# A change to a kernel

A Trainium2 kernel in raw Bass. Each change is traced through the code before it is run; then its result is given, and at the end why.

## The inputs

From the reference program:

~~~python
D_MODEL = 2048
BATCH = 1
SEQ = 256
DEPTH = 1
DEC_BATCH = 8
DEC_SEQ = 8
PAST_LEN = 2048
PAGE_SIZE = 128
HEAD_DIM = 64
ATTN_WIDTH = D_MODEL // 2
N_HEADS_A = ATTN_WIDTH // HEAD_DIM
N_KV_HEADS = 4
GQA = N_HEADS_A // N_KV_HEADS
KV_WIDTH = N_KV_HEADS * HEAD_DIM
CMP_BLOCK = 32
CMP_STRIDE = 16
SEL_BLOCK = 64
SEL_TOPK = 16
WINDOW = 512
SEL_Q_BLOCK = 32
WIN_Q_BLOCK = 128
NUM_BUCKETS = 32
MAX_DISTANCE = 128
SSM_WIDTH = D_MODEL // 4
SSM_GROUP = 16
SSM_GROUPS = SSM_WIDTH // SSM_GROUP
SSM_STATE = 64
GMLP_WIDTH = D_MODEL // 4
GMLP_GROUPS = 4
GMLP_GROUP_DIM = GMLP_WIDTH // GMLP_GROUPS
CHUNK = 128
MIX_WIDTH = ATTN_WIDTH + SSM_WIDTH + GMLP_WIDTH
IN_SPLITS = (ATTN_WIDTH, 6 * KV_WIDTH, 3 * N_HEADS_A, SSM_WIDTH, GMLP_WIDTH, GMLP_WIDTH)
IN_WIDTH = ATTN_WIDTH + 6 * KV_WIDTH + 3 * N_HEADS_A + SSM_WIDTH + 2 * GMLP_WIDTH
MOE_GROUPS = 4
EXPERTS_PER_GROUP = 4
N_EXPERTS = MOE_GROUPS * EXPERTS_PER_GROUP
INNER_TOP_K = 2
D_EXPERT = D_MODEL // 4
EPS = 1e-6
~~~

The reference program's inputs, by name, type and shape:

~~~text
x_prompt: float32 [1, 256, 2048]
x_sample: float32 [8, 8, 2048]
cache_kv_cmp: float32 [160, 1, 128, 4, 2, 64]
cache_kv_sel: float32 [160, 1, 128, 4, 2, 64]
cache_kv_win: float32 [8, 1, 512, 4, 2, 64]
state_ssm_re: float32 [8, 1, 32, 64]
state_ssm_im: float32 [8, 1, 32, 64]
page_table: int32 [8, 16]
rel_bias: float32 [32, 16]
norm_mix: float32 [1, 2048]
w_in: float32 [1, 2048, 4144]
qk_norm: float32 [1, 4, 64]
cmp_pos: float32 [1, 2, 32, 64]
cmp_w1: float32 [1, 2, 2048, 64]
cmp_w2: float32 [1, 2, 64, 64]
ssm_a_re: float32 [1, 32, 64]
ssm_a_im: float32 [1, 32, 64]
ssm_log_dt: float32 [1, 32]
ssm_b_re: float32 [1, 32, 64, 16]
ssm_b_im: float32 [1, 32, 64, 16]
ssm_c_re: float32 [1, 32, 16, 64]
ssm_c_im: float32 [1, 32, 16, 64]
ssm_d: float32 [1, 512]
ssm_glu_w: float32 [1, 512, 512]
ssm_glu_b: float32 [1, 512]
gmlp_norm: float32 [1, 512]
gmlp_ws: float32 [1, 4, 128, 128]
gmlp_bs: float32 [1, 4, 128]
out_norm: float32 [1, 2048]
w_out: float32 [1, 2048, 2048]
norm_ffn: float32 [1, 2048]
router_group_w: float32 [1, 2048, 4]
router_group_b: float32 [1, 4]
router_expert_w: float32 [1, 4, 2048, 4]
router_expert_b: float32 [1, 4, 4]
expert_w1: float32 [1, 16, 2048, 512]
expert_w3: float32 [1, 16, 2048, 512]
expert_w2: float32 [1, 16, 512, 2048]
~~~

## The kernel

This version passes the check below. Parts that the changes do not touch are left out, as marked.

~~~python
from contextlib import ExitStack
import numpy as np
import concourse.bass as bass
from concourse import mybir
F32 = mybir.dt.float32
F32R = mybir.dt.float32r
I32 = mybir.dt.int32
ALU = mybir.AluOpType
ACT = mybir.ActivationFunctionType
AX_X = mybir.AxisListType.X
P = 128
D = 2048
# ... lines 13 to 15 left out
T = SEQ + NTS
ROWS = (P, P, NTS)
# ... lines 18 to 38 left out
HALF = 64
NEXP = 16
# ... lines 41 to 97 left out
def view(ap, *dims):
    return bass.AP(ap.tensor, ap.offset, [list(ap.ap[0])] + [list(d) for d in dims])
def dram(ap, offset, *dims):
    return bass.AP(ap.tensor, offset, [list(d) for d in dims])
# ... lines 102 to 108 left out
    def wait(self, n=None):
# ... lines 110 to 122 left out
def split_turned_act(act, jobs, tmp, sems, high_T):
    turned, stored, high, low = sems
    for n, (t, k0) in enumerate(jobs):
        act.wait_ge(stored, n + 1)
        split_high(act.copy, high_T[:, k0:k0 + 4, t * P:t * P + ROWS[t]], tmp[n % 2][:, :, :ROWS[t]]).then_inc(high, 1)
# ... lines 128 to 145 left out
def phase_norm_in(nc, m, io):
    with ExitStack() as ctx:
# ... lines 148 to 154 left out
        tps = ctx.enter_context(nc.psum_tensor("norm_tps", [P, 4, 512], F32))
        const_in, feat_in, gain_in = m.sem("const_in"), m.sem("feat_in"), m.sem("gain_in")
        x_in = [m.sem(f"x_in{t}") for t in range(3)]
        eps_set, feat_turned, feat_ready = m.sem("eps_set"), m.sem("feat_turned"), m.sem("feat_ready")
        rms_ready, rstd_ready, h_ready = m.sem("rms_ready"), m.sem("rstd_ready"), m.sem("h_ready")
# ... lines 160 to 168 left out
        def _(sp):
            for t in range(3):
                src = dram(io["x_prompt"], t * P * D, (D, P), (1, D)) if t < 2 else dram(io["x_sample"], 0, (D, NTS), (1, D))
                sp.dma_start(x[:ROWS[t], t, :], src).then_inc(x_in[t], 16)
# ... lines 173 to 187 left out
        def _(dve):
# ... lines 189 to 195 left out
            for t in range(3):
# ... lines 197 to 200 left out
                dve.tensor_scalar(h[:r, t, :], x[:r, t, :], rstd[:r, t:t + 1], None, ALU.mult).then_inc(h_ready, 1)
# ... lines 202 to 205 left out
        def _(act):
            act.wait_ge(eps_set, 2)
            for t in range(3):
                r = ROWS[t]
                act.wait_ge(x_in[t], 16)
# ... lines 211 to 217 left out
        def _(pe):
# ... lines 219 to 226 left out
            for n in range(12):
                t, q = divmod(n, 4)
                r = ROWS[t]
                pe.wait_ge(h_ready, t + 1)
# ... lines 231 to 240 left out
        self.slots, self.highs, self.lows, self.landed = slots, highs, lows, landed
        self.high, self.low, self.used = m.sem(name + "_w_high"), m.sem(name + "_w_low"), m.sem(name + "_w_used")
def load_piece(sp, matrix, width, slots, landed, chunk, q):
    src = matrix[0, q * 512:(q + 1) * 512, bass.ds(chunk * width, width)]
    sp.dma_start(slots[q][:], src.rearrange("(k p) n -> p k n", p=P)).then_inc(landed[q], 16)
# ... lines 246 to 295 left out
def stream_act(act, z, copy_out):
    def split(i, n):
        act.wait_ge(z.landed[n % 4], i * 32 + (n // 4 + 1) * 16)
        act.wait_ge(z.used, i * 8 + (n + 1))
        split_high(act.copy, z.highs[n % 4][:], z.slots[n % 4][:]).then_inc(z.high, 1)
# ... lines 301 to 307 left out
def phase_project(nc, m, io):
    with ExitStack() as ctx:
# ... lines 310 to 329 left out
        def _(dve):
            def copy_out(i, c):
# ... lines 332 to 336 left out
                dve.tensor_tensor(m.proj[:NTS, 2, bass.ds((2 * i + c) * PCH, PCH)], acc[c][2][:NTS, :PCH], second[c][:], ALU.add).then_inc(free_v, 1)
# ... lines 338 to 340 left out
        def _(act):
            def copy_out(i, c):
                act.wait_ge(z.used, i * 8 + (4 * c + 8))
                act.copy(second[c][:], acc[c][2][NTS:, :PCH]).then_inc(free_a, 1)
# ... lines 345 to 354 left out
def compress_weights(sp, m, io):
# ... lines 356 to 360 left out
    sp.dma_start(m.w2[:], dram(io["cmp_w2"], 0, (HD, P), (1, HD))).then_inc(m.cmp_w_in, 16)
# ... lines 362 to 368 left out
        self.tiles = 8 if s < NB else 1
# ... lines 370 to 384 left out
def phase_compress(nc, m, io):
    kv_flat = NKV * 2 * HD
    with ExitStack() as ctx:
        sb = lambda n, sh: ctx.enter_context(nc.sbuf_tensor(n, sh, F32))
        psm = lambda n, sh: ctx.enter_context(nc.psum_tensor(n, sh, F32))
# ... lines 390 to 395 left out
        n_ = lambda n: m.sem("cmp_" + n)
# ... lines 397 to 428 left out
        def _(pe):
# ... lines 430 to 472 left out
            def key_sums(s, q):
                pe.wait_ge(squared, s + 1)
                pe.matmul(kps[:, :2 * q.blocks], m.const("half_ones"), ksq[:, :2 * q.blocks], start=True, stop=True).then_inc(sum_made, 1)
# ... lines 476 to 502 left out
        def store_turned(eng, copy, q, kv, me, sem):
            for g in range(q.tiles):
                n = q.first[kv] + g
                if n % 2 == me:
                    eng.wait_ge(turned, n + 1)
                    copy(xT[:, g * 512:(g + 1) * 512], tps[:, n % 4, :]).then_inc(sem, 1)
        def store_heads(eng, copy, q, t, me, sem):
            for g in range(4):
                n = q.heads + g
                if n % 2 == me:
                    eng.wait_ge(turned, n + 1)
                    copy(m.qkT[:, 3 * g:3 * g + 3, t * P:t * P + ROWS[t]], view(tps[:, n % 4, :], (P, 3), (1, ROWS[t]))).then_inc(sem, 1)
# ... lines 515 to 588 left out
        def _(act):
            def move_half(s, q, kv):
# ... lines 591 to 593 left out
                act.copy(late[rows[kv], :NKV * q.hb], zps[late_rows[kv], kv, :NKV * q.hb]).then_inc(moved, 1)
# ... lines 595 to 599 left out
            def values(s, q):
                act.wait_ge(made, s + 1)
                act.copy(q.vc, vps[:q.blocks, :KVW]).then_inc(v_stored, 1)
# ... lines 603 to 637 left out
def load_sample_rows(eng, m, io, half, b, kv, wrows, wsem, rows, sem, turned=None, free=None):
    src = io["cache_kv_win"][bass.ds(b, 1)].rearrange("b l (t p) h k d -> k t p (b l h) d", p=P)[kv]
    if free is not None:
        eng.wait_ge(turned, free - 6)
    for t in range(half, 4, 2):
        eng.dma_start(view(wrows[:, t, :], (HD, NKV), (1, HD)), src[t]).then_inc(wsem[half], 16)
    for j in range(half, NPG, 2):
        if free is not None and j // 2 % 2 == 0 and j > 1:
            eng.wait_ge(turned, free - 6 + j // 4 * 2)
# ... lines 647 to 649 left out
def phase_prompt_attention(nc, m, io):
    steps = [(t, h) for t in range(2) for h in range(NKV)]
    kv_flat = NKV * 2 * HD
    with ExitStack() as ctx:
        sb = lambda n, sh: ctx.enter_context(nc.sbuf_tensor(n, sh, F32))
# ... lines 655 to 661 left out
        S = ctx.enter_context(nc.psum_tensor("pa_S", [P, 4, 512], F32))
        X = ctx.enter_context(nc.psum_tensor("pa_X", [P, 512], F32))
        tps = ctx.enter_context(nc.psum_tensor("pa_tps", [P, 2, 512], F32))
        O = ctx.enter_context(nc.psum_tensor("pa_O", [P, 512], F32))
        bias_tri = sb("pa_bias", [P, NQ, 2 * P])
        near = sb("bias_new_keys", [P, NS])
        A, bt, t1 = sb("s5_small", [P, 16, ST]), sb("s5_b_part", [P, 2, ST, SC]), sb("s5_power_part", [P, 2, ST, CH // 2])
        n_ = lambda n: m.sem("pa_" + n)
# ... lines 670 to 715 left out
        def _(pe):
# ... lines 717 to 738 left out
            for i, (t, h) in enumerate(steps):
# ... lines 740 to 743 left out
                for j, (br, kt) in enumerate(groups(t)):
# ... lines 745 to 747 left out
                    for g in range(G):
                        if br:
                            mm = pe.transpose(tps[:, n % 2, g * P:(g + 1) * P], lg[i % 4][:, br - 1, g, kt * P:(kt + 1) * P], m.const("ident"))
                        else:
                            mm = pe.transpose(tps[:nc_, n % 2, g * P:(g + 1) * P], lc[i][:, g, :nc_], m.const("ident"))
# ... lines 753 to 758 left out
                for g in range(G):
                    pe.matmul(X[:, 256 + g * HD:256 + (g + 1) * HD], pTc[:nc_, g * P:(g + 1) * P],
# ... lines 761 to 769 left out
        def _(dve):
            v = Chain(dve, v_step)
            dve.wait_ge(tri_in, 16)
            def cmp_logits():
                dve.wait_ge(cmp_scores, 1)
                for i, (t, h) in enumerate(steps):
                    nc_ = NC_P if t else 7
                    dve.scalar_tensor_tensor(out=lc[i][:, :, :nc_], in0=view(X[:, i * 64:], (16, G), (1, nc_)), scalar=SCALE,
# ... lines 778 to 803 left out
            for i, (t, h) in enumerate(steps):
# ... lines 805 to 818 left out
                v.link(dve.tensor_tensor(view(oc[:], (HD, G), (1, HD)), view(X[:, 256:], (HD, G), (1, HD)), view(fac[:], (1, G), (0, HD)), ALU.mult))
# ... lines 820 to 830 left out
            dve.tensor_tensor(view(m.bias_new[:, 0, :], (NS, NB * NB), (1, NS)), view(m.const("own_seq"), (NS, NB * NB), (1, NS)),
# ... lines 832 to 837 left out
        def _(act):
# ... lines 839 to 850 left out
            for i, (t, h) in enumerate(steps):
                nc_ = NC_P if t else 7
                for j, (br, kt) in enumerate(groups(t)):
# ... lines 854 to 857 left out
                    if br:
                        act.copy(pT[:, (br - 1) * 2 + kt, :], tps[:, n % 2, :]).then_inc(stored, 1)
                    else:
                        act.copy(pTc[:nc_, :], tps[:nc_, n % 2, :]).then_inc(stored, 1)
# ... lines 862 to 865 left out
SA_NOW = (("w0", "a"), ("w1", "a"))
# ... lines 867 to 899 left out
def phase_sample_attention(nc, m, io):
    kv_flat = NKV * 2 * HD
    NK = PAST + NTS
    with ExitStack() as ctx:
        sb = lambda n, sh: ctx.enter_context(nc.sbuf_tensor(n, sh, F32))
# ... lines 905 to 914 left out
        psm = lambda n, sh: ctx.enter_context(nc.psum_tensor(n, sh, F32))
        tps, S, X, O = psm("sa_tps", [P, 2, 512]), psm("sa_S", [P, 4, 512]), psm("sa_X", [P, 512]), psm("sa_O", [P, 512])
        n_ = lambda n: m.sem("sa_" + n)
        k_in, v_in, wk_in, wv_in = m.row_in
        pages_used, wrows_used = n_("pages_used"), n_("wrows_used")
        q_ready, x_ready, turned, stored_v, stored_a = n_("q_ready"), n_("x_ready"), n_("turned"), n_("stored_v"), n_("stored_a")
# ... lines 921 to 925 left out
        zeroed, v_step = n_("zeroed"), n_("v_step")
# ... lines 927 to 930 left out
        def load_keys(eng, half, b, free=None):
            load_sample_rows(eng, m, io, half, b, 0, wkrows, wk_in, krows, k_in, turned, free)
# ... lines 933 to 950 left out
        def _(pe):
            I = m.const("ident")
            def turn(g, name, tiles):
                g.wait_bank(pe, stored, name)
                for c, (src, w) in enumerate(tiles):
                    mm = pe.transpose(tps[:w, g.bank(name), c * P:(c + 1) * P], src, I)
# ... lines 957 to 960 left out
            def turn_keys(b, g):
# ... lines 962 to 965 left out
                for n in range(8):
                    quad, p = divmod(n, 2)
                    turn(g, f"k{n}", [(krows[:, quad * 4 + t, p * P:(p + 1) * P], P) for t in range(4)])
            def first_logits(b, g):
                pe.wait_ge(q_ready, b + 1)
                for p in range(2):
                    pe.matmul(X[p * 64:p * 64 + 64, 256:256 + NTS], qb[:, p, :], m.qkT[:, 10 + p, 2 * P:], start=True, stop=True)
                for p in range(2):
                    mm = pe.matmul(X[p * 64:p * 64 + 64, :NC_S], qb[:, p, :], kcb[:, p * NC_S:(p + 1) * NC_S], start=True, stop=True)
                mm.then_inc(x_ready, 1)
# ... lines 976 to 980 left out
            def compressed(b):
                pe.matmul(X[:, 128:128 + NBLK], pTc[:], m.const("overlap"), start=True, stop=True).then_inc(u_ready, 1)
                pe.wait_ge(early_read, b + 1)
                pe.matmul(S[:, 1, :KVW], pTc[:], m.vc_s[:, bass.ds(b * KVW, KVW)], start=True, stop=True).then_inc(oc_ready, 1)
                pe.wait_ge(u_stored, b + 1)
                pe.matmul(X[:, 192:192 + NBLK], m.const("sum_group"), U[:], start=True, stop=True).then_inc(score_ready, 1)
            def step(b, more, before):
# ... lines 988 to 996 left out
                for p in range(2):
                    mm = pe.matmul(X[p * 64:p * 64 + 64, 320:320 + NTS], qb[:, p, :], m.qkT[:, 8 + p, 2 * P:], start=True, stop=True)
# ... lines 999 to 1007 left out
                turn(g, "w1", [(Lw[:, 3 * P:4 * P], P), (Lw[:, 4 * P:4 * P + NTS], NTS)])
# ... lines 1009 to 1013 left out
                g.wait_stored(pe, stored, "w1")
# ... lines 1015 to 1048 left out
        def copy_turned(eng, copy, g, name):
# ... lines 1050 to 1055 left out
            elif name == "w1":
# ... lines 1057 to 1059 left out
            elif name[0] == "k":
                quad, p = divmod(int(name[1]), 2)
# ... lines 1062 to 1068 left out
            for dst, s_ in pairs:
                c = copy(dst, s_)
            c.then_inc(stored[e], 1)
        def copy_mine(eng, copy, g, names, mine):
            for name, e in names:
                if e == mine:
                    copy_turned(eng, copy, g, name)
        @block.vector
        def _(dve):
            def set_q(b):
                for hh in range(2):
                    r0 = hh * HD
                    dve.tensor_copy(view(qb[r0:r0 + HD, 0, hh * 32:], (64, 2), (NS, G), (1, NS)),
                                         view(m.qkT[r0:r0 + HD, 0, bass.ds(b * NS + 2 * P, NS)], (G * T, 2), (T, G), (1, NS)))
                dve.tensor_copy(kcb[:], m.kc_s[:, bass.ds(b * (2 * NC_S), 2 * NC_S)]).then_inc(q_ready, 1)
            def first_softmaxes(b, v):
                dve.wait_ge(x_ready, b + 1)
                v.mark(dve.scalar_tensor_tensor(out=Lc[:], in0=X[:, :NC_S], scalar=SCALE, in1=m.bias_cmp[:], op0=ALU.mult, op1=ALU.add))
                dve.wait_ge(x_ready, b + 1)
                v.link(dve.scalar_tensor_tensor(out=Lw[:, WIN:], in0=X[:, 256:256 + NTS], scalar=SCALE,
                                                in1=m.bias_new[:, bass.ds(b, 1), :].rearrange("p a b -> p (a b)"), op0=ALU.mult, op1=ALU.add))
# ... lines 1090 to 1096 left out
            def compressed_probs(b, v, g):
                v.mark(dve.tensor_copy(gb[:, 0:1], m.gate_s[:, 0, bass.ds(b, 1)]))
# ... lines 1099 to 1102 left out
            def block_parts(b):
                dve.wait_ge(u_ready, b + 1)
                dve.tensor_copy(U[:], X[:, 128:128 + NBLK]).then_inc(u_stored, 1)
# ... lines 1106 to 1111 left out
            def step(b, more):
                v = Chain(dve, v_step, b * m.SA_V + V0)
                g = sa_step(b, more)
                v.mark(dve.tensor_copy(gb[:, 1:3], view(m.gate_s[:, 1, bass.ds(b, 1)], (NB, 2))))
# ... lines 1116 to 1118 left out
                dve.tensor_tensor(sc[:], X[:, 192:192 + NBLK], m.const("sel_keep"), ALU.mult).then_inc(score_read, 1)
                dve.wait_ge(score_read, b + 1)
                v.link(dve.tensor_tensor(sc[:], sc[:], m.const("sel_force"), ALU.add))
# ... lines 1122 to 1138 left out
                dve.scalar_tensor_tensor(out=Ls[:, PAST:], in0=X[:, 320:320 + NTS], scalar=SCALE,
                                         in1=m.bias_new[:, bass.ds(b, 1), :].rearrange("p a b -> p (a b)"), op0=ALU.mult, op1=ALU.add).then_inc(sel_read, 1)
# ... lines 1141 to 1166 left out
            dve.memset(qb[:], 0.0).then_inc(zeroed, 1)
            dve.wait_ge(zeroed, 1)
# ... lines 1169 to 1183 left out
        def _(act):
# ... lines 1185 to 1189 left out
            def store_o(b):
                act.wait_ge(o_done, b + 2)
                act.dma_start(io["o_rows"][bass.ds(b, 1)].rearrange("b p d -> p (b d)"), osum[:]).then_inc(o_out, 16)
            def step(b, more):
                g = sa_step(b, more)
                copy_mine(act, act.copy, g, SA_NOW + (SA_NEXT if more else ()), "a")
# ... lines 1196 to 1199 left out
                copy_mine(act, act.copy, g, SA_LAST, "a")
                store_o(b)
            act.sem_inc(o_out, 16)
            copy_mine(act, act.copy, sa_first(), SA_FIRST, "a")
# ... lines 1204 to 1214 left out
    sb = lambda n, sh: scope.enter_context(nc.sbuf_tensor(n, sh, F32, side="right"))
# ... lines 1216 to 1219 left out
    sb = lambda n, sh: scope.enter_context(nc.sbuf_tensor(n, sh, F32, side="right"))
# ... lines 1221 to 1319 left out
def phase_s5(nc, m, io):
    with ExitStack() as ctx:
        sb = lambda n, sh: ctx.enter_context(nc.sbuf_tensor(n, sh, F32))
# ... lines 1323 to 1335 left out
        tps = ctx.enter_context(nc.psum_tensor("s5_tps", [P, 4, 512], F32))
        yps = ctx.enter_context(nc.psum_tensor("s5_yps", [P, 4, 512], F32))
        n_ = lambda n: m.sem("s5_" + n)
# ... lines 1339 to 1359 left out
        def _(pe):
            pe.wait_ge(in_done, N_IN)
            I = m.const("ident")
            n = 0
            for t in range(3):
                if n >= 4:
                    pe.wait_ge(stored, n - 3)
                for k in range(4):
                    mm = pe.transpose(tps[:, n % 4, k * P:k * P + ROWS[t]], m.proj[:ROWS[t], t, O_U + k * P:O_U + (k + 1) * P], I[:ROWS[t], :ROWS[t]])
                mm.then_inc(turned, 1)
                n += 1
            for ri in range(2):
                mm = pe.transpose(tps[:, 3, ri * P:(ri + 1) * P], h0r[:, ri, :], I)
            mm.then_inc(turned, 1)
            pe.wait_ge(bx_ready, 1)
            for ri in range(2):
                for k in range(4):
                    mm = pe.transpose(yps[:, ri, k * P:(k + 1) * P], view(bx[:, ri, 4 * k, 0, :], (1, P)), I)
                mm.then_inc(turned, 1)
            pe.wait_ge(stored, 6)
            for j in range(2 * ST):
                ri, i = divmod(j, ST)
# ... lines 1382 to 1388 left out
            for ri in range(2):
                for k in range(4):
                    mm = pe.transpose(yps[:, ri, k * P:(k + 1) * P], view(cx[:, ri, k, 0, :], (1, P)), I)
# ... lines 1392 to 1400 left out
            for ri in range(2):
                pe.transpose(tps[:, ri, :P], view(ends[:, ri, 0, :], (1, P)), I).then_inc(ends_turned, 1)
            pe.transpose(tps[:2 * ST, 2, :P], view(endp[:, 0, :], (1, 2 * ST)), I).then_inc(ends_turned, 1)
# ... lines 1404 to 1418 left out
            pe.matmul(tps[:, 3, :T], m.const("ones"), y[:, 0, :], start=True, stop=True).then_inc(sum_made, 1)
        @block.scalar
        def _(act):
            for j in range(1, 2 * ST, 2):
                ri, i = divmod(j, ST)
                act.wait_ge(x_made, j + 1)
                act.copy(H[:, ri, i, :], x_bank(j)[:, :T]).then_inc(x_stored[1], 1)
            for ri in range(2):
                act.wait_ge(ct_turned, ri + 1)
                act.copy(view(CT[:, ri, 0, :], (1, 512)), yps[:, ri, :]).then_inc(ct_stored, 1)
# ... lines 1429 to 1437 left out
            for mo in range(4):
                act.wait_ge(n_ready, mo + 1)
                split_high(act.copy, m.ssmTh[:, mo, :T], y[:, mo, :]).then_inc(n_high, 1)
# ... lines 1441 to 1461 left out
        def _(pool):
            c = Chain(pool, pool_step)
            pool.wait_ge(in_done, N_IN)
            for ri in range(2):
                for par in range(2):
                    last = pool.tensor_scalar(cx[:, ri, :, par, :], craw[:, ri], m.const("even_group")[:, par:par + 1], (1.0, -1.0)[ri], ALU.mult, ALU.mult)
# ... lines 1468 to 1474 left out
        def _(dve):
# ... lines 1476 to 1478 left out
            for ri in range(2):
                for par in range(2):
                    last = ts(bx[:, ri, :, par, :], bb[:, ri], m.const("low_half")[:, par:par + 1], None, ALU.mult)
# ... lines 1482 to 1493 left out
            for j in range(0, 2 * ST, 2):
                ri, i = divmod(j, ST)
# ... lines 1496 to 1536 left out
            gated = view(parts[:, 0, 0, 0, 0:1], (T, 4), (1, T))
            for mo in range(4):
                dve.wait_ge(sig, mo + 1)
                v.link(tt(gated[:, mo, :], yg[:, mo, :], sg[:, mo, :], ALU.mult))
                v.link(tt(y[:, mo, :], gated[:, mo, :], gated[:, mo, :], ALU.mult))
# ... lines 1542 to 1548 left out
            for mo in range(4):
                for at, outer, inner in in_time:
                    out = view(y[:, mo, at:], (inner[1], outer[1]), (1, inner[1]))
                    last = dve.scalar_tensor_tensor(out=out, in0=view(gated[:, mo, at:], outer, inner), scalar=m.feat[:, oc + mo:oc + mo + 1],
# ... lines 1553 to 1559 left out
def phase_gmlp(nc, m, io):
    with ExitStack() as ctx:
        sb = lambda n, sh: ctx.enter_context(nc.sbuf_tensor(n, sh, F32))
# ... lines 1563 to 1566 left out
        tps = ctx.enter_context(nc.psum_tensor("gm_tps", [P, 512], F32))
        sps = ctx.enter_context(nc.psum_tensor("gm_sps", [NTS, 64], F32))
        mps = ctx.enter_context(nc.psum_tensor("gm_mix", [P, 3, 512], F32))
        n_ = lambda n: m.sem("gm_" + n)
# ... lines 1571 to 1589 left out
        def _(pe):
            pe.wait_ge(in_done, 32)
            for g in range(4):
                mm = pe.transpose(tps[:, g * P:(g + 1) * P], ws[:, g, :], m.const("ident"))
            mm.then_inc(turned, 1)
            pe.wait_ge(wT_ready, 1)
            pe.matmul(sps[:, :32], m.const("spread8"), view(wT[:NS, 0, :], (P, 4), (1, NS)), start=True, stop=True)
            pe.matmul(sps[:, 32:36], m.const("spread8"), m.feat[:NS, bs:bs + 4], start=True, stop=True).then_inc(spread, 1)
# ... lines 1598 to 1605 left out
        def _(dve):
            v = Chain(dve, v_step)
            dve.wait_ge(turned, 1)
            dve.tensor_tensor(wT[:], view(tps[:], (P, 4), (1, P)), view(m.const("causal_T"), (0, 4), (1, P)), ALU.mult).then_inc(wT_ready, 1)
            dve.wait_ge(spread, 1)
            v.link(dve.tensor_copy(bsS[:], sps[:, 32:36]))
            dve.tensor_tensor(view(wS[:, 0, :], (NTS, 4), (NS, NB), (1, NS)), view(sps[:], (NS, 4), (0, NB), (1, NS)),
                              view(m.const("causal_seq_T"), (0, 4), (NS, NB), (1, NS)), ALU.mult).then_inc(wS_ready, 1)
# ... lines 1614 to 1634 left out
def turn_with_gain_pe(pe, m, src, tps, jobs, ready, turned, stored):
    for n, (t, k0) in enumerate(jobs):
# ... lines 1637 to 1640 left out
        for j in range(4):
            mm = pe.transpose(tps[:, n % 2, j * P:j * P + r], src(t, k0 + j), m.const("ident")[:r, :r])
        mm.then_inc(turned, 1)
def phase_merge(nc, m, io):
    with ExitStack() as ctx:
        sb = lambda n, sh: ctx.enter_context(nc.sbuf_tensor(n, sh, F32))
        junk, ssq, rms, rstd = sb("mg_junk", [P, 1024]), sb("mg_ssq", [P, 6]), sb("mg_rms", [P, 6]), sb("mg_rstd", [P, 6])
        tps = ctx.enter_context(nc.psum_tensor("mg_tps", [P, 2, 512], F32))
        n_ = lambda n: m.sem("mg_" + n)
# ... lines 1650 to 1658 left out
        def _(sp):
            sp.wait_ge(m.out_done, m.n_out)
            for q in range(4):
                load_piece(sp, io["w_out"], 512, m.ring, m.w_out_landed, 0, q)
# ... lines 1663 to 1682 left out
        def _(dve):
            v = Chain(dve, v_step)
            for i in range(6):
                t, c = divmod(i, 2)
                r = ROWS[t]
                dve.wait_ge(rooted, i + 1)
                v.link(dve.reciprocal(rstd[:r, i:i + 1], rms[:r, i:i + 1]))
                dve.tensor_scalar(part(t, c), part(t, c), rstd[:r, i:i + 1], None, ALU.mult).then_inc(normed, 1)
            split_turned_dve(dve, jobs, lambda n: tps[:, n % 2, :], tmp,
                             lambda k0: m.feat[:, FEAT_AT["out_norm"][0] + (k0 if k0 < 8 else 12):][:, :4],
                             sems, m.agTh, m.agTl)
# ... lines 1694 to 1700 stand in the diff
    else:
        part = src[:, c * 512:(c + 1) * 512, :].rearrange("e (p k) n -> p (e k n)", p=P)
    sp.dma_start(view(m.expert_slots[n][:], (1, D)), part).then_inc(m.ex_landed[n], 16)
def cat(ag, ssm, k):
    return ssm[:, k - 8, :] if 8 <= k < 12 else ag[:, k if k < 8 else k - 4, :]
def phase_out(nc, m, io):
    NCH = D // 512
    with ExitStack() as ctx:
        sb = lambda n, sh: ctx.enter_context(nc.sbuf_tensor(n, sh, F32))
        acc = [[ctx.enter_context(nc.psum_tensor(f"out_acc{c}{t}", [P, 512], F32)) for t in range(3)] for c in range(2)]
        n_ = lambda n: m.sem("out_" + n)
        free_v, free_a, x_in, main = n_("acc_free_v"), n_("acc_free_a"), n_("x_in"), n_("main_added")
        second = sb("out_second", [NTS, 512])
        z = Stream(m, "out", NCH // 2, 512, io["w_out"], lambda k: cat(m.agTh, m.ssmTh, k), lambda k: cat(m.agTl, m.ssmTl, k), m.ring, m.high, m.low, m.w_out_landed)
        m.ex_landed = [m.sem(f"ex_landed{s}") for s in range(CHUNKS)]
# ... lines 1716 to 1718 left out
        def _(sp):
            for t in range(3):
                src = dram(io["x_prompt"], t * P * D, (D, P), (1, D)) if t < 2 else dram(io["x_sample"], 0, (D, NTS), (1, D))
                sp.dma_start(m.x1[:ROWS[t], t, :], src).then_inc(x_in, 16)
# ... lines 1723 to 1740 left out
        def _(dve):
            def copy_out(i, c):
                dve.wait_ge(x_in, 48)
                dve.wait_ge(z.used, i * 8 + (4 * c + 8))
                for t in range(3):
                    r = ROWS[t]
                    x = m.x1[:r, t, bass.ds((2 * i + c) * 512, 512)]
# ... lines 1748 to 1755 left out
        def _(act):
            def copy_out(i, c):
                act.wait_ge(z.used, i * 8 + (4 * c + 8))
                act.wait_ge(free_v, i * 2 + (c + 2))
                act.copy(second[:], acc[c][2][NTS:, :]).then_inc(free_a, 1)
# ... lines 1761 to 1771 left out
def phase_route(nc, m, io):
    with ExitStack() as ctx:
        sb = lambda n, sh: ctx.enter_context(nc.sbuf_tensor(n, sh, F32))
# ... lines 1775 to 1782 left out
        cnt, nt, start = sb("rt_cnt", [P, NEXP]), sb("rt_nt", [P, NEXP]), sb("rt_start", [P, NEXP])
        full, ahead = sb("rt_full", [P, NEXP, 5]), sb("rt_ahead", [P, NEXP, NEXP])
        rel, actv, upto = sb("rt_rel", [P, ENTRIES, NEXP]), sb("rt_active", [P, ENTRIES, NEXP]), sb("rt_upto", [P, ENTRIES, NEXP])
        w_t, w_e, w_any = sb("rt_wtile", [P, ENTRIES]), sb("rt_wexpert", [P, ENTRIES]), sb("rt_wany", [P, ENTRIES])
        plan = sb("rt_plan", [1, ENTRIES + 2])
        tps = ctx.enter_context(nc.psum_tensor("rt_tps", [P, 2, 512], F32))
# ... lines 1789 to 1792 left out
        n_ = lambda n: m.sem("rt_" + n)
        turned, stored, logits, chosen, counted = n_("turned"), n_("stored"), n_("logits"), n_("chosen"), n_("counted")
        sel16 = lambda t: view(sel[:, 4 * t, :], (1, NEXP))
# ... lines 1796 to 1806 left out
        def _(pe):
# ... lines 1808 to 1812 left out
            for n, (t, k0) in enumerate(jobs):
# ... lines 1814 to 1816 left out
                for j in range(4):
                    mm = pe.transpose(tps[:, n % 2, j * P:j * P + r], m.x1[:r, t, (k0 + j) * P:(k0 + j + 1) * P], m.const("ident")[:r, :r])
# ... lines 1819 to 1830 left out
            for t in range(3):
                mm = pe.matmul(cps[:, :NEXP], m.const("ones"), sel16(t), start=(t == 0), stop=(t == 2))
            mm.then_inc(counted, 1)
            for t in range(3):
                for t2 in range(t + 1):
                    mm = pe.matmul(pps[:, 16 * t:16 * t + 16], m.const("before" if t2 == t else "ones"), sel16(t2), start=(t2 == 0), stop=(t2 == t))
# ... lines 1837 to 1849 left out
        def _(pool):
            p = Chain(pool, pool_step)
            I = m.const("ident")
# ... lines 1853 to 1855 left out
            p.link(pool.tensor_tensor(fold2[:], I[:, :64], I[:, 64:], ALU.add))
            pool.tensor_tensor(fold[:], fold2[:, :32], fold2[:, 32:], ALU.add).then_inc(folded, 1)
        @block.vector
        def _(dve):
# ... lines 1860 to 1887 left out
            v.link(tt(b_, b_, view(m.const("earlier4"), (0, 15), (4, 4), (1, 4)), ALU.mult))
# ... lines 1889 to 1892 left out
            v.link(ts(oh[:, 2, :], oh[:, 2, :], m.const("low_half")[:, 0:1], None, ALU.mult))
# ... lines 1894 to 1898 left out
            v.link(dve.tensor_copy(cnt[:], cps[:, :NEXP]))
            v.link(tt(full[:], view(cnt[:], (1, NEXP), (0, 5)), view(m.const("full_tiles"), (0, NEXP), (1, 5)), ALU.is_gt))
            v.link(red(nt[:], full[:], AX_X, ALU.add))
            v.link(ts(nt[:, 0:1], nt[:, 0:1], 1.0, None, ALU.max))
            v.link(tt(ahead[:], view(nt[:], (0, NEXP), (1, NEXP)), view(m.const("earlier16"), (16, NEXP), (1, NEXP)), ALU.mult))
            v.link(red(start[:], ahead[:], AX_X, ALU.add))
            v.link(tt(rel[:], view(m.const("iota"), (1, ENTRIES), (0, NEXP)), view(start[:], (0, ENTRIES), (1, NEXP)), ALU.subtract))
            v.mark(ts(actv[:], rel[:], -0.5, None, ALU.is_gt))
            v.link(tt(upto[:], rel[:], view(nt[:], (0, ENTRIES), (1, NEXP)), ALU.is_lt))
            v.link(tt(actv[:], actv[:], upto[:], ALU.mult))
            v.mark(tt(upto[:], actv[:], view(m.const("iota"), (0, ENTRIES), (1, NEXP)), ALU.mult))
# ... lines 1910 to 1919 left out
            v.link(dve.scalar_tensor_tensor(out=m.entry_at[:], in0=w_t[:], scalar=float(HALF), in1=m.entry_at[:], op0=ALU.mult, op1=ALU.add))
            dve.wait_ge(counted, 2)
            place = view(m.place[:], (1, 3 * NEXP))
            chosen16 = view(sel[:], (1, 3 * NEXP))
            v.link(dve.scalar_tensor_tensor(out=place, in0=pps[:, :48], scalar=NOWHERE, in1=chosen16, op0=ALU.add, op1=ALU.mult))
            v.link(ts(place, place, -NOWHERE, None, ALU.add))
            dve.wait_ge(exps, 1)
            v.mark(red(sm[:, :3], ex[:, :3, :], AX_X, ALU.add))
            v.link(tt(ex[:, 3:, :], ex[:, 3:, :], sel[:], ALU.mult))
            v.link(red(sm[:, 3:], ex[:, 3:, :], AX_X, ALU.add))
            v.link(ts(sm[:, 3:], sm[:, 3:], 1e-30, None, ALU.max))
            v.link(dve.reciprocal(sm[:], sm[:]))
# ... lines 1932 to 1946 stand in the diff
        X = m.proj[:, 0, D:D + D // 2]
        Y = ctx.enter_context(nc.psum_tensor("ex_Y", [P, 2, 512], F32))
        A = ctx.enter_context(nc.psum_tensor("ex_A", [P, 2, 512], F32))
        B = ctx.enter_context(nc.psum_tensor("ex_B", [P, 4, 512], F32))
# ... lines 1951 to 1961 stand in the diff
        @block.gpsimd
        def _(pool):
            pool.memset(DTn[:], 0.0)
            pool.memset(DT[:], 0.0)
            pool.memset(yh[:], 0.0)
            pool.memset(ysb[:], 0.0).then_inc(zeroed, 1)
            pool.sem_inc(paused, 1)
            pool.wait_ge(m.h2_out, 48)
            def fetch(w):
                pool.wait_ge(id_ready, w + 1)
                pool.wait_ge(paused, w + 1)
                pool.tensor_tensor(pause[:], eps[:1], eps[:1], ALU.mult).then_inc(paused, 1)
                pool.indirect_dma_start(out=X, out_offset=None, in_=io["h2_rows"],
                                        in_offset=bass.IndirectOffsetOnAxis(ap=idx[:, :1], axis=0)).then_inc(x_in, 16)
# ... lines 1976 to 1980 left out
        def _(sp):
            more = sp.value_load(m.plan[0:1, ENTRIES + 1:ENTRIES + 2], min_val=1, max_val=ENTRIES - 2)
            with sp.Fori(0, more) as i:
                e = sp.value_load(m.plan[0:1, bass.ds(i + 1, 1)], min_val=0, max_val=NEXP - 1)
                for n in range(CHUNKS):
                    sp.wait_ge(free, i * CHUNKS + (n + 1))
                    expert_piece(sp, m, io, e, n)
            for t in range(3):
                dst = dram(io["y_prompt"], t * P * D, (D, P), (1, D)) if t < 2 else dram(io["y_sample"], 0, (D, NTS), (1, D))
                sp.wait_ge(last_added, 2 * t + 2)
                m.store(sp, dst, m.x1[:ROWS[t], t, :])
            sp.wait_ge(m.out_done, m.n_out)
            sp.wait_ge(m.p_cmp_out, 32)
# ... lines 1994 to 2007 stand in the diff
                for part in (yh, ysb):
                    for fh in range(2):
                        rows = slice(fh * HALF, fh * HALF + HALF)
                        mm = pe.matmul(B[:, u % 2 * 2 + fh, :], DT[rows, t * P:(t + 1) * P].bitcast(F32R), part[rows, b, :].bitcast(F32R),
# ... lines 2012 to 2036 stand in the diff
                            pe.wait_ge(y_low, w * 2 + 2)
                            pe.wait_ge(DT_ready, w + 1)
# ... lines 2039 to 2068 stand in the diff
            pe.wait_ge(DT_ready, entries + 1)
            pe.wait_ge(x_ready, entries * 2 + 2)
            for u in range(UNITS):
                if u >= 2:
                    pe.wait_ge(last_added, u - 1)
                give_back(u).then_inc(last_back, 1)
        @block.scalar
# ... lines 2076 to 2088 stand in the diff
        @block.vector
# ... lines 2090 to 2096 stand in the diff
                    d = dve.tensor_scalar(view(Dm[:, t, :], (HALF, 2), (1, HALF)), view(m.const("iota"), (0, 2), (1, HALF)), sl[:, t:t + 1], None, ALU.is_equal)
# ... lines 2098 to 2132 stand in the diff
                    split_low(dve, ysb[:, b, :], Y[:, b, :], yh[:, b, :]).then_inc(y_low, 1)
            for u in range(UNITS):
                dve.wait_ge(last_back, u + 1)
                add_back(u, last_added)
class Memory:
    pass
def memory(nc, ctx):
    m = Memory()
    m.pack, at = constants()
    m.sem = nc.alloc_semaphore
    sb = lambda name, shape: ctx.enter_context(nc.sbuf_tensor(name, shape, F32))
    m.cpack = sb("cpack", list(m.pack.shape))
    def const(name):
        off, rows, cols = at[name]
        return m.cpack[:rows, off:off + cols]
    m.const = const
    free = at["bias_onehot"][0]
    m.rt_w, m.rt_b = view(m.cpack[:, free:], (20, KT), (1, 20)), m.cpack[:, free + 20 * KT:free + 20 * KT + 20]
# ... lines 2151 to 2157 left out
    m.place, m.gate = sb("token_places", [P, 3, NEXP]), sb("token_gates", [P, 3, NEXP])
# ... lines 2159 to 2188 left out
def weights_memory(nc, m, scope):
    sb = lambda s, n: s.enter_context(nc.sbuf_tensor(n, [P, 4, 512], F32, side="right"))
    m.ring = [sb(scope, f"w_raw{i}") for i in range(RING)]
    with ExitStack() as s:
        m.high, m.low = zip(*((sb(s, f"w_high{i}"), sb(s, f"w_low{i}")) for i in range(RING)))
    m.expert_slots = m.ring + [sb(scope, f"expert_slot{i}") for i in range(RING, CHUNKS)]
def decoder_step(nc, io):
    with ExitStack() as ctx:
        ctx.enter_context(nc.allow_non_contiguous_dma(reason="small tables, and diagonals of the bias row"))
        m = memory(nc, ctx)
        def sb(scope, name, shape):
            return scope.enter_context(nc.sbuf_tensor(name, shape, F32))
        m.proj = sb(ctx, "proj", [P, 3, IN_W])
        with ExitStack() as s:
# ... lines 2203 to 2207 left out
            m.w1, m.w2 = sbr("cmp_w1s", [P, 2, 8, P]), sbr("cmp_w2s", [P, HD])
# ... lines 2209 to 2270 left out
~~~

## The check

Each version is built for the chip and then run in the instruction-level simulator with its race detector on. The run must end, and the outputs must be finite and agree with the reference within bounds. A version can fail by a data race, a semaphore race, a deadlock, NaN or inf, wrong values, a read of memory that it has not written, or a refusal by the build. The simulator fills memory that was never written with NaN and refuses most reads of bytes that still belong to an earlier tile.

## Change 1, to the kernel above

~~~diff
--- before.py
+++ after.py
@@ -1694,7 +1694,7 @@
 RING = 4
 CHUNKS = 12
 def expert_piece(sp, m, io, e, n):
-    mat, c = ("w1", "w3", "w2")[n // 4], n % 4
+    mat, c = (("w1", "w3")[n % 2], n // 2) if n < 8 else ("w2", n - 8)
     src = {"w1": io["expert_w1"], "w3": io["expert_w3"], "w2": io["expert_w2"]}[mat][0, bass.ds(e, 1)]
     if mat == "w2":
         part = src[:, c * P:(c + 1) * P, :].rearrange("e p n -> p (e n)")
@@ -1932,15 +1932,15 @@
             v.link(tt(view(sm[:, 3:], (4, 3), (1, 4)), view(sm[:, 3:], (4, 3), (1, 4)), view(sm[:, :3], (1, 3), (0, 4)), ALU.mult))
             v.link(tt(view(m.gate[:], (4, 12), (1, 4)), ex[:, 3:, :], view(sm[:, 3:], (1, 12), (0, 4)), ALU.mult))
 UNITS = 6
-UNIT_AT = {n: n - 1 for n in range(1, 1 + UNITS)}
+UNIT_AT = {1: 0, 2: 1, 3: 2, 4: 3, 5: 4}
 def phase_moe(nc, m, io):
     with ExitStack() as ctx:
         sb = lambda n, sh: ctx.enter_context(nc.sbuf_tensor(n, sh, F32))
         ring = m.expert_slots
         Dm, XT = sb("ex_D", [P, 3, P]), sb("ex_XT", [P, 2, 4, 2, HALF])
         DTn, DT = sb("ex_DT_next", [P, 3 * P]), sb("ex_DT", [P, 3 * P])
-        sl, gcol, gsl = sb("ex_slot", [P, 3]), sb("ex_gate_col", [P, 3]), sb("ex_gate", [P, 1])
-        s1, hid, hT = sb("ex_silu", [P, 256]), sb("ex_hid", [P, 256]), sb("ex_hT", [P, 2, 2, HALF])
+        sl, facts, gsl, gnext = sb("ex_slot", [P, 3]), sb("ex_id_gate", [P, 3, 2]), sb("ex_gate", [P, 1]), sb("ex_gate_next", [P, 1])
+        s1, hid, hT = sb("ex_silu", [P, 512]), sb("ex_hid", [P, 512]), sb("ex_hT", [P, 2, 2, HALF])
         ysb, yh = sb("ex_y", [P, 2, 512]), sb("ex_y_high", [P, 2, 512])
         idx = ctx.enter_context(nc.sbuf_tensor("ex_token", [P, 1], I32))
         pause, eps = sb("ex_pause", [1, 1]), m.eps
@@ -1951,11 +1951,11 @@
         n_ = lambda n: m.sem("ex_" + n)
         landed = m.ex_landed
         free, D_ready, D_turned, DT_next, DT_ready = n_("slot_free"), n_("D_ready"), n_("D_turned"), n_("DT_next"), n_("DT_ready")
-        g_made, g_ready, slot_ready, id_made, id_ready = n_("g_made"), n_("g_ready"), n_("slot_ready"), n_("id_made"), n_("id_ready")
+        slot_ready, id_made, id_ready = n_("slot_ready"), n_("id_made"), n_("id_ready")
         x_in, x_made, x_ready, silu, gated = n_("x_in"), n_("x_made"), n_("x_ready"), n_("silu"), n_("gated")
         h_turned, h_ready, y_high, y_low = n_("h_turned"), n_("h_ready"), n_("y_high"), n_("y_low")
         back, added, last_back, last_added = n_("back"), n_("added"), n_("last_back"), n_("last_added")
-        zeroed, paused = n_("zeroed"), n_("paused")
+        zeroed, paused, gate_moved = n_("zeroed"), n_("paused"), n_("gate_moved")
         block = ctx.enter_context(nc.Block())
         def count(eng):
             return eng.value_load(m.plan[0:1, ENTRIES:ENTRIES + 1], min_val=2, max_val=ENTRIES - 1)
@@ -1994,14 +1994,18 @@
         @block.tensor
         def _(pe):
             I = m.const("ident")
-            def token_ids():
+            def token_facts():
                 for t in range(3):
-                    mm = pe.matmul(A[:, 1, 510:511], Dm[:ROWS[t], t, :], m.const("token_id")[:ROWS[t], t:t + 1], start=(t == 0), stop=(t == 2))
+                    mm = pe.matmul(A[:, 1, 510:512], Dm[:ROWS[t], t, :], facts[:ROWS[t], t, :], start=(t == 0), stop=(t == 2))
                 mm.then_inc(id_made, 1)
+            def turn_D(tiles):
+                for t in tiles:
+                    mm = pe.transpose(A[:, 1, t * P:t * P + ROWS[t]], Dm[:ROWS[t], t, :], I[:ROWS[t], :ROWS[t]])
+                return mm
             def turn_x():
                 for c in range(2):
                     for j in range(4):
-                        mm = pe.transpose(B[:, 2 + c, j * P:(j + 1) * P], view(X[:, c * 512 + j:], (4, P)), I)
+                        mm = pe.transpose(B[:, c, j * P:(j + 1) * P], view(X[:, c * 512 + j:], (4, P)), I)
                     mm.then_inc(x_made, 1)
             def give_back(u):
                 t, b = divmod(u, 2)
@@ -2012,25 +2016,18 @@
                                        start=(part is yh), stop=(part is ysb))
                 return mm
             pe.wait_ge(D_ready, 1)
-            token_ids()
+            token_facts()
+            pe.wait_ge(id_ready, 1)
+            pe.wait_ge(zeroed, 1)
+            turn_D((0, 2, 1)).then_inc(D_turned, 1)
             pe.wait_ge(x_in, 16)
             turn_x()
-            pe.wait_ge(zeroed, 1)
             with pe.Fori(0, count(pe)) as w:
-                pe.wait_ge(x_ready, w * 2 + 2)
-                for n in range(CHUNKS):
-                    mat, c = divmod(n, 4)
-                    if n == 0:
-                        for t in range(3):
-                            mm = pe.matmul(A[:, 1, 511:512], Dm[:ROWS[t], t, :], gcol[:ROWS[t], t:t + 1], start=(t == 0), stop=(t == 2))
-                        mm.then_inc(g_made, 1)
-                        pe.wait_ge(id_ready, w + 1)
-                        for t in range(3):
-                            mm = pe.transpose(A[:, 1, t * P:t * P + ROWS[t]], Dm[:ROWS[t], t, :], I[:ROWS[t], :ROWS[t]])
-                        mm.then_inc(D_turned, 1)
+                def between(n):
                     if n == 2:
                         pe.wait_ge(D_ready, w + 2)
-                        token_ids()
+                        pe.wait_ge(DT_next, w + 1)
+                        token_facts()
                     if n in UNIT_AT:
                         u = UNIT_AT[n]
                         if u == 0:
@@ -2039,30 +2036,39 @@
                         if u >= 2:
                             pe.wait_ge(added, w * UNITS + (u - 1))
                         give_back(u).then_inc(back, 1)
-                    if n == 4:
-                        pe.wait_ge(DT_next, w + 1)
-                        pe.wait_ge(g_ready, w + 1)
-                        pe.wait_ge(id_ready, w + 2)
-                    if n == 8:
+                pe.wait_ge(x_ready, w * 2 + 2)
+                for c in range(4):
+                    for mat in range(2):
+                        pe.wait_ge(landed[2 * c + mat], w * 16 + 16)
+                    for j in range(4):
+                        if j % 2 == 0:
+                            between(2 * c + j // 2)
+                        for mat in range(2):
+                            mm = pe.matmul(A[mat * HALF:mat * HALF + HALF, 0, :], XT[:, c % 2, j, c // 2, :], ring[2 * c + mat][:, j, :],
+                                           start=(c == 0 and j == 0), stop=(c == 3 and j == 3))
+                    mm.then_inc(free, 2)
+                pe.wait_ge(added, w * UNITS + 4)
+                give_back(UNITS - 1).then_inc(back, 1)
+                pe.wait_ge(added, w * UNITS + 5)
+                pe.wait_ge(x_in, w * 16 + 32)
+                turn_x()
+                pe.wait_ge(id_ready, w + 2)
+                turn_D((0, 2))
+                pe.wait_ge(gated, w + 1)
+                turn_D((1,)).then_inc(D_turned, 1)
+                for c in range(4):
+                    mm = pe.transpose(A[:, 0, c % 2 * P + c // 2 * HALF:][:, :HALF], hid[HALF:, c * P:(c + 1) * P], I[HALF:, HALF:])
+                mm.then_inc(h_turned, 1)
+                pe.wait_ge(h_ready, w + 1)
+                for c in range(4):
+                    n = 8 + c
+                    pe.wait_ge(landed[n], w * 16 + 16)
+                    if c == 2:
                         pe.wait_ge(added, w * UNITS + UNITS)
-                        pe.wait_ge(x_in, w * 16 + 32)
-                        turn_x()
-                        pe.wait_ge(gated, w + 1)
-                        for b in range(2):
-                            mm = pe.transpose(B[:, 0, b * P:(b + 1) * P], hid[:, b * P:(b + 1) * P], I)
-                        mm.then_inc(h_turned, 1)
-                        pe.wait_ge(h_ready, w + 1)
-                    pe.wait_ge(landed[n], w * 16 + 16)
-                    if mat < 2:
-                        for j in range(4):
-                            for fh in range(2):
-                                mm = pe.matmul(A[fh * HALF:fh * HALF + HALF, mat, :256], XT[:, c % 2, j, c // 2, :],
-                                               ring[n][:, j, fh * 256:fh * 256 + 256], start=(c == 0 and j == 0), stop=(c == 3 and j == 3))
-                    else:
-                        for b in range(2):
-                            for fh in range(2):
-                                mm = pe.matmul(Y[fh * HALF:fh * HALF + HALF, b, :], hT[:, c % 2, c // 2, :],
-                                               ring[n][:, 2 * b + fh, :], start=(c == 0), stop=(c == 3))
+                    for b in range(2):
+                        for fh in range(2):
+                            mm = pe.matmul(Y[fh * HALF:fh * HALF + HALF, b, :], hT[:, c % 2, c // 2, :],
+                                           ring[n][:, 2 * b + fh, :], start=(c == 0), stop=(c == 3))
                     mm.then_inc(free, 1)
             entries = count(pe)
             pe.wait_ge(y_low, entries * 2 + 2)
@@ -2076,13 +2082,13 @@
         def _(act):
             act.sem_inc(DT_ready, 1)
             with act.Fori(0, count(act)) as w:
-                act.wait_ge(free, w * CHUNKS + 4)
-                act.activation(s1[:], A[:, 0, :256], ACT.Silu).then_inc(silu, 1)
+                act.wait_ge(free, w * CHUNKS + 8)
+                act.activation(s1[HALF:, :], A[:HALF, 0, :], ACT.Silu).then_inc(silu, 1)
+                act.wait_ge(h_turned, w + 1)
+                act.copy(view(hT[:, 0, 0, :], (1, 256)), A[:, 0, :256]).then_inc(h_ready, 1)
                 act.wait_ge(back, w * UNITS + UNITS)
                 act.wait_ge(DT_next, w + 1)
                 act.copy(DT[:].bitcast(F32R), DTn[:]).then_inc(DT_ready, 1)
-                act.wait_ge(h_turned, w + 1)
-                act.copy(view(hT[:, 0, 0, :], (1, 256)), B[:, 0, :256]).then_inc(h_ready, 1)
                 act.wait_ge(free, w * CHUNKS + CHUNKS)
                 for b in range(2):
                     split_high(act.copy, yh[:, b, :], Y[:, b, :]).then_inc(y_high, 1)
@@ -2090,7 +2096,7 @@
         def _(dve):
             def places(w):
                 e = dve.value_load(m.plan[0:1, bass.ds(w, 1)], min_val=0, max_val=NEXP - 1)
-                dve.tensor_copy(gcol[:], view(m.gate[:, 0, bass.ds(e, 1)], (NEXP, 3)))
+                dve.tensor_copy(view(facts[:, 0, 1:2], (2, 3)), view(m.gate[:, 0, bass.ds(e, 1)], (NEXP, 3)))
                 dve.tensor_tensor(sl[:], view(m.place[:, 0, bass.ds(e, 1)], (NEXP, 3)), view(m.entry_at[:, bass.ds(w, 1)], (0, 3)), ALU.subtract).then_inc(slot_ready, 1)
                 dve.wait_ge(slot_ready, w + 1)
                 for t in range(3):
@@ -2098,35 +2104,40 @@
                 d.then_inc(D_ready, 1)
             def take_ids(w):
                 dve.wait_ge(id_made, w + 1)
+                dve.tensor_copy(gnext[:], A[:, 1, 511:512])
                 dve.tensor_tensor(idx[:], A[:, 1, 510:511], m.const("low_half")[:, 1:2], ALU.add).then_inc(id_ready, 1)
             def take_x(w):
                 for c in range(2):
                     dve.wait_ge(x_made, w * 2 + (c + 1))
-                    dve.tensor_tensor(XT[:, c], view(B[:, 2 + c, :], (P, 4), (HALF, 2), (1, HALF)),
+                    dve.tensor_tensor(XT[:, c], view(B[:, c, :], (P, 4), (HALF, 2), (1, HALF)),
                                       view(m.ffn_gain[:, c * 4:], (1, 4), (8, 2), (0, HALF)), ALU.mult).then_inc(x_ready, 1)
             def add_back(u, sem):
                 t, b = divmod(u, 2)
                 r = ROWS[t]
                 x = m.x1[:r, t, b * 1024:(b + 1) * 1024]
                 dve.tensor_tensor(x, view(B[:r, u % 2 * 2, :], (1, 1024)), x, ALU.add).then_inc(sem, 1)
+            dve.tensor_copy(view(facts[:, 0, 0:1], (2, 3)), m.const("token_id"))
             places(0)
             dve.sem_inc(y_low, 2)
             take_ids(0)
             take_x(0)
             with dve.Fori(0, count(dve)) as w:
-                dve.wait_ge(g_made, w + 1)
+                dve.wait_ge(id_ready, w + 1)
+                dve.tensor_copy(gsl[:], gnext[:]).then_inc(gate_moved, 1)
                 dve.wait_ge(D_turned, w + 1)
-                dve.tensor_copy(gsl[:], A[:, 1, 511:512]).then_inc(g_ready, 1)
                 dve.wait_ge(DT_ready, w + 1)
                 dve.tensor_copy(DTn[:, :T], A[:, 1, :T]).then_inc(DT_next, 1)
                 places(w + 1)
+                dve.wait_ge(gate_moved, w + 1)
                 take_ids(w + 1)
-                for u in range(UNITS):
+                for u in range(UNITS - 1):
                     dve.wait_ge(back, w * UNITS + (u + 1))
                     add_back(u, added)
                 dve.wait_ge(silu, w + 1)
                 dve.wait_ge(free, w * CHUNKS + 8)
-                dve.scalar_tensor_tensor(out=hid[:], in0=A[:, 1, :256], scalar=gsl[:], in1=s1[:], op0=ALU.mult, op1=ALU.mult).then_inc(gated, 1)
+                dve.scalar_tensor_tensor(out=hid[HALF:, :], in0=A[HALF:, 0, :], scalar=gsl[HALF:, :], in1=s1[HALF:, :], op0=ALU.mult, op1=ALU.mult).then_inc(gated, 1)
+                dve.wait_ge(back, w * UNITS + UNITS)
+                add_back(UNITS - 1, added)
                 take_x(w + 1)
                 for b in range(2):
                     dve.wait_ge(y_high, w * 2 + (b + 1))
~~~

### Trace

1. The diff, in order.
- `expert_piece`: pieces 0 to 7 alternate w1 and w3 with c = n // 2; pieces 8 to 11 stay w2.
- `UNIT_AT`: units 0 to 4 at n = 1 to 5; unit 5 moves after the matmuls.
- Buffers: `gcol` becomes column 1 of `facts` [P,3,2]; `gnext` is new; `s1` and `hid` grow to 512 columns.
- Semaphores: `g_made` and `g_ready` go, `gate_moved` comes.
- PE: `token_facts` writes A bank 1, columns 510:512; `turn_D` is split; `turn_x` uses B banks 0 and 1; w1 and w3 results share A bank 0 by partition half; `free` takes +2; h transposes go to A bank 0.
- ACT: Silu at free +8, with a partition shift; the hT copy moves ahead of the DT copy.
- DVE: gate through `gnext`; five add_backs before `hid`, the sixth after.

2. Do pieces and slots agree? PE reads `ring[2 * c + mat]` after `landed[2 * c + mat]`. n = 5 gives mat w3, c = 2, and PE uses 2*2+1 = 5. For w2, n = 8 + c matches. XT stays indexed `c % 2, j, c // 2` over the same 512-row chunk. Preloads of entry 0 are in left-out lines; printed `phase_moe` uses the new mapping throughout.

3. Does `free` still guard the slots? At w = 0 it goes 2, 4, 6, 8, then 9 to 12. SP wants n+1 to reload slot n: slot 0 wants 1 and slot 1 wants 2, both met only after the last w3 matmul of c = 0. Slot 8 wants 9, given by w2 c = 0. At w = 3 the base is 36, so Silu waits for 44, again the end of c = 3. The Trainium skill says matmuls complete in program order (TensorE: Matmul & The Clock Gate), so the +2 on the last covers the pair. That skill also speaks of compute semaphores going by 1; the printed code has `dve.sem_inc(y_low, 2)` but no printed engine-attached +2. Whether the builder objects to it is not shown, so a small doubt remains.

4. Are the new accumulations sound? w1 goes to A[0:64, 0, :] and w3 to A[64:128, 0, :], each 512 fp32, one bank. Both use start at c = 0, j = 0. The skill's PSUM page gives the zero region as bank × written quadrants, so w3's start clears quadrants 2 and 3 only. Work interleaved by `between` goes to A bank 1 or B. These groups are not disturbed.

5. Does the hidden layout survive? Silu writes `s1[HALF:, :]` from `A[:HALF, 0, :]`. A read at partition 64 with a write at 0 already stands in `act.copy(second[:], acc[c][2][NTS:, :])`, and both starts here are quadrant starts. The DVE instruction has one PSUM tensor, and every operand starts at 64. The transpose takes `hid[HALF:, c * P:(c + 1) * P]` with `I[HALF:, HALF:]`, giving [128, 64]. Destination columns for c = 0..3 are 0, 128, 64, 192, exactly hT[:, c%2, c//2, :]. All 256 columns are written before ACT copies them. The lower halves of `s1` and `hid` are never read.

6. Who else uses A bank 0 then? PE waits `gated, w + 1`; DVE reached it after `silu`, so both readers are finished. The next PE write there, c = 0 of the next trip, follows `pe.wait_ge(h_ready, w + 1)`. The four transposes share one row tile, and the full-array turn before them goes to bank 1.

7. A bank 1. Prologue: `token_facts`, id_made = 1; DVE reads 511, then 510, id_ready = 1; PE waits for it before `turn_D`. Trip 0: DVE waits D_turned 1 and DT_ready 1, copies DTn, DT_next = 1; PE's second `token_facts` waits D_ready 2 and DT_next 1. The trip's closing `turn_D((0, 2))` waits id_ready 2. Middle trip w = 3: DT_next 4, id_ready 5. PE never writes the bank beside a DVE read.

8. Could Dm or `facts` be overwritten early? `places(w + 1)` follows DVE's wait on D_turned w+1, which sits on the last transpose of D(w), and `token_facts` for w precedes that on PE. Column 0 of `facts` is written before `places(0)`, and PE's first read waits D_ready 1. `view(facts[:, 0, 0:1], (2, 3))` takes elements 0, 2, 4 of a six-element row and column 1 takes 1, 3, 5, as `facts[:, t, :]` expects. The shape of `token_id` is left out; its old use reached 128 rows and column 2.

9. Is the gate of the right entry used? gsl is copied from gnext after id_ready w+1, whose increment follows the gnext write. `take_ids(w + 1)` overwrites gnext only after gate_moved w+1, and that wait also covers `hid` reading gsl. The slots are duplicated in Dm, so gsl[64:] holds the same 64 gates as the lower half. The next gsl write comes after the previous trip's `hid` through h_turned, h_ready, free and y_high.

10. B banks. Even units use 0 and 1, odd units 2 and 3. Unit 2 waits added 6w+1, unit 3 6w+2, unit 4 6w+3, unit 5 6w+4. `turn_x` waits 6w+5, so unit 4 is read; DVE may still read unit 5 in banks 2 and 3. The next unit 0 follows x_ready 2(w+1)+2. The next unit 1 follows the c == 2 wait for 6w+6. After the loop, x_ready entries*2+2 guards unit 0.

11. Can the new order lock? Trip w: DVE posts DT_next and D_ready, and PE answers id_made w+2. Units 0 to 4 alternate. PE ends c = 3 with free +8, sends unit 5 once added is 6w+4, then wants 6w+5, which DVE gives without unit 5. ACT gives silu, DVE gives gated, PE gives h_turned, and ACT copies hT before waiting on back. PE's c == 2 wait is met by DVE's sixth add, placed after `hid` and before `take_x`. With w = 0 and with the last trip no wait points backwards. Pool's x_in needs id_ready w+2 and its own counts.

12. Are DT, DTn, yh and ysb still protected? PE's `zeroed` wait now precedes D_turned 1, so DVE's first DTn write follows the memsets. DTn is rewritten after DT_ready w+1. ACT rewrites DT and yh only after back 6w+6. Y is rewritten after PE's y_low 2w+2 at unit 0. `idx` is rewritten after the preceding gather reached x_in and x_made; X is refilled after id_ready w+2, which follows `turn_x`.

13. Space grows by 1024 + 1024 + 12 + 4 = 2064 bytes per partition before padding. The total cannot be formed from the printed lines. PSUM remains 2 + 2 + 4 = 8 banks.

14. No fault was found. The riskiest new access is the h transpose into A bank 0 over the w1 and w3 sums, closed by `pe.wait_ge(gated, w + 1)` with DVE's earlier wait on silu. The +2 increment and the SBUF total are the remaining doubts. A pass is the forecast.

Verdict before the run: it passes the check (chance of passing: 85 in 100).

### Result

The version passed the check. It also gave the right result on a Trainium2 chip.

## Why change 1 passed

A near version failed with a data race:

~~~text
RaceCondition: Single-core race (core 0)
WRITE(ex_DT_next) without proper synchronization with prior op WRITE(ex_DT_next) which is Pool instruction #338, but this WRITE is only synchronized with Pool instructions through #337.
Prior Instruction I-10627 :  PL Memset out=[dt.float32@ex_DT_next_set:[[384, 128], [1, 384]]] mode=Const constant=0 
Current Instruction I-11095 : DVE TensorCopy wait:S[ex_DT_ready]>=R[DVE_tmp_11089] out=[dt.float32@ex_DT_next_set:[[384, 128], [1, 320]]] in=[dt.float32@ex_A_set+512:[[1024, 128], [1, 320]]]  update:S[ex_DT_next]++1
~~~

From that version to this one:

~~~diff
--- before.py
+++ after.py
@@ -1999,8 +1999,8 @@
                     mm = pe.matmul(A[:, 1, 510:512], Dm[:ROWS[t], t, :], facts[:ROWS[t], t, :], start=(t == 0), stop=(t == 2))
                 mm.then_inc(id_made, 1)
-            def turn_D():
-                for t in range(3):
+            def turn_D(tiles):
+                for t in tiles:
                     mm = pe.transpose(A[:, 1, t * P:t * P + ROWS[t]], Dm[:ROWS[t], t, :], I[:ROWS[t], :ROWS[t]])
-                mm.then_inc(D_turned, 1)
+                return mm
             def turn_x():
                 for c in range(2):
@@ -2019,8 +2019,8 @@
             token_facts()
             pe.wait_ge(id_ready, 1)
-            turn_D()
+            pe.wait_ge(zeroed, 1)
+            turn_D((0, 2, 1)).then_inc(D_turned, 1)
             pe.wait_ge(x_in, 16)
             turn_x()
-            pe.wait_ge(zeroed, 1)
             with pe.Fori(0, count(pe)) as w:
                 def between(n):
@@ -2053,10 +2053,11 @@
                 pe.wait_ge(x_in, w * 16 + 32)
                 turn_x()
+                pe.wait_ge(id_ready, w + 2)
+                turn_D((0, 2))
                 pe.wait_ge(gated, w + 1)
+                turn_D((1,)).then_inc(D_turned, 1)
                 for c in range(4):
                     mm = pe.transpose(A[:, 0, c % 2 * P + c // 2 * HALF:][:, :HALF], hid[HALF:, c * P:(c + 1) * P], I[HALF:, HALF:])
                 mm.then_inc(h_turned, 1)
-                pe.wait_ge(id_ready, w + 2)
-                turn_D()
                 pe.wait_ge(h_ready, w + 1)
                 for c in range(4):
~~~

The easiest place to break was the first write of `DTn`. Pool clears it with `pool.memset(DTn[:], 0.0)` and signals only on the last memset, `pool.memset(ysb[:], 0.0).then_inc(zeroed, 1)`. DVE never waits on `zeroed`; its copy into `DTn` waits on `D_turned` and `DT_ready`. ACT posts the first `DT_ready` with a bare `act.sem_inc(DT_ready, 1)`, which orders nothing against Pool. `D_turned` carries the order: `pe.wait_ge(zeroed, 1)` stands before `turn_D((0, 2, 1)).then_inc(D_turned, 1)`.

In the near version `turn_D()` posted `D_turned` before PE waited on `zeroed`. The message names that pair: Pool memset #338 of `ex_DT_next` and the DVE TensorCopy into it, synchronized only through #337. The rule comes from the message and the code: a wait protects a later writer on another engine only if it stands before the increment which that writer awaits.

In the kernel before the change, the same copy was protected because PE waited on `zeroed` ahead of its loop, while `D_turned` was posted inside it. The near version on a chip: not run.

The trace in hindsight. The forecast was right. Step 12 decided it: PE's `zeroed` wait "now precedes D_turned 1", so the first DTn write follows the memsets. The last step names another access as the riskiest, the h transpose, though its closing line holds. Step 2 left the preloads, step 8 the `token_id` shape and step 13 the SBUF total to left-out lines; step 3 left the builder's view of `then_inc(free, 2)` open. The pass settles these for the build and simulator, and the chip's right result shows no harm from the +2 there.

To carry over. When a first handshake moves from inside a loop to the prologue, check that each one-time wait it used to follow, such as the one for another engine's memsets, still stands before the increment that releases the writer.
